# Rework of the FF1 block-product loop: evacuation, weight sums and residual-row staging moved to fixed places beside the multiplies

A Trainium2 kernel in Tile, reviewed for correctness before it was run.

## The reference

~~~python
import jax, jax.numpy as jnp
from jax import lax
import numpy as np
D_MODEL = 2048
BATCH = 1
SEQ = 512
DEPTH = 1
HEAD_DIM = 128
ATTN_WIDTH = D_MODEL // 2
ATTN_HEADS = ATTN_WIDTH // HEAD_DIM
POOL_WIDTH = D_MODEL // 2
POOL_WINDOWS = (2, 4, 8, 16)
POOL_GROUPS = len(POOL_WINDOWS)
POOL_GROUP_WIDTH = POOL_WIDTH // POOL_GROUPS
DILATED_PATTERNS = ((128, 1), (512, 4), (2048, 16))
SUB_BLOCK = 128
D_FF = 4 * D_MODEL
ROPE_THETA = 10000.0
LN_EPS = 1e-5
DEEPNORM_ALPHA = (2.0 * DEPTH) ** 0.25
DEEPNORM_BETA = (8.0 * DEPTH) ** -0.25
IN_SPLITS = (ATTN_WIDTH, 2 * ATTN_WIDTH, 3 * ATTN_WIDTH, 3 * ATTN_WIDTH + POOL_WIDTH,
             3 * ATTN_WIDTH + POOL_WIDTH + D_MODEL)
IN_WIDTH = 3 * ATTN_WIDTH + POOL_WIDTH + 2 * D_MODEL
kernel_name = "dilated_attn_pool_gated_hybrid_deepnorm"
def layer_norm(x, g, b):
    xf = x.astype(jnp.float32)
    mu = jnp.mean(xf, axis=-1, keepdims=True)
    var = jnp.mean(jnp.square(xf - mu), axis=-1, keepdims=True)
    return ((xf - mu) * lax.rsqrt(var + LN_EPS) * g.astype(jnp.float32) + b.astype(jnp.float32)).astype(x.dtype)
def rope(t, positions):
    half = HEAD_DIM // 2
    inv_freq = ROPE_THETA ** (-jnp.arange(half, dtype=jnp.float32) / half)
    ang = positions.astype(jnp.float32)[..., None] * inv_freq
    cos = jnp.cos(ang)[:, :, None, :]
    sin = jnp.sin(ang)[:, :, None, :]
    t1 = t[..., :half].astype(jnp.float32)
    t2 = t[..., half:].astype(jnp.float32)
    return jnp.concatenate([t1 * cos - t2 * sin, t2 * cos + t1 * sin], axis=-1).astype(t.dtype)
def dilated_window_attention(q, k, v, window, dilation):
    B, S, H, Dh = q.shape
    span = window // dilation
    blk = SUB_BLOCK
    assert span <= blk
    unit = dilation * blk
    s_pad = -(-S // unit) * unit
    m_len = s_pad // dilation
    nb = m_len // blk
    def to_blocks(t):
        t = jnp.pad(t, ((0, 0), (0, s_pad - S), (0, 0), (0, 0)))
        t = t.reshape(B, m_len, dilation, H, Dh).transpose(0, 2, 1, 3, 4)
        return t.reshape(B, dilation, nb, blk, H, Dh)
    def with_prev(t):
        prev = jnp.pad(t, ((0, 0), (0, 0), (1, 0), (0, 0), (0, 0), (0, 0)))[:, :, :-1]
        return jnp.concatenate([prev, t], axis=3)
    qb = to_blocks(q)
    kw = with_prev(to_blocks(k))
    vw = with_prev(to_blocks(v))
    s = jnp.einsum('brnqhd,brnkhd->brnhqk', qb, kw,
                   preferred_element_type=jnp.float32) * (HEAD_DIM ** -0.5)
    qi = jnp.arange(blk)[:, None]
    kj = jnp.arange(2 * blk)[None, :]
    dist = qi + blk - kj
    band = (dist >= 0) & (dist <= span)
    valid = band[None] & ((jnp.arange(nb)[:, None, None] > 0) | (kj >= blk)[None])
    s = jnp.where(valid[None, None, :, None], s, -jnp.inf)
    mx = jnp.max(s, axis=-1, keepdims=True)
    p = jnp.exp(s - mx)
    l = jnp.sum(p, axis=-1)
    o = jnp.einsum('brnhqk,brnkhd->brnqhd', p, vw.astype(jnp.float32))
    o = o / jnp.swapaxes(l, 3, 4)[..., None]
    lse = jnp.swapaxes(mx[..., 0] + jnp.log(l), 3, 4)
    o = o.reshape(B, dilation, m_len, H, Dh).transpose(0, 2, 1, 3, 4).reshape(B, s_pad, H, Dh)[:, :S]
    lse = lse.reshape(B, dilation, m_len, H).transpose(0, 2, 1, 3).reshape(B, s_pad, H)[:, :S]
    return o, lse
def pool_mixer(u, w_pool, pool_scale):
    B, S, _ = u.shape
    ug = u.reshape(B, S, POOL_GROUPS, POOL_GROUP_WIDTH)
    pooled = []
    for g, w in enumerate(POOL_WINDOWS):
        xg = ug[:, :, g].astype(jnp.float32)
        c = jnp.cumsum(xg, axis=1)
        c_lag = jnp.pad(c, ((0, 0), (w, 0), (0, 0)))[:, :S]
        count = jnp.minimum(jnp.arange(1, S + 1), w).astype(jnp.float32)[None, :, None]
        pooled.append((c - c_lag) / count - xg)
    p = jnp.stack(pooled, axis=2).astype(u.dtype)
    y = jnp.einsum('bsgc,gcd->bsgd', p, w_pool).reshape(B, S, POOL_WIDTH)
    return y * pool_scale
def setup_inputs(seed: int = 0) -> dict:
    key = jax.random.key(seed)
    ks = jax.random.split(key, 20)
    f32 = jnp.float32
    def nrm(k, shape, fan_in, gain=1.0):
        return jax.random.normal(k, shape, f32) * (gain * fan_in ** -0.5)
    x = jax.random.normal(ks[0], (BATCH, SEQ, D_MODEL), f32)
    positions = (jnp.arange(SEQ, dtype=jnp.int32)[None, :]
                 + jax.random.randint(ks[1], (BATCH, 1), 0, 1024, dtype=jnp.int32))
    w_in = jnp.concatenate([
        nrm(ks[2], (DEPTH, D_MODEL, 2 * ATTN_WIDTH), D_MODEL),
        nrm(ks[3], (DEPTH, D_MODEL, ATTN_WIDTH), D_MODEL, DEEPNORM_BETA),
        nrm(ks[4], (DEPTH, D_MODEL, POOL_WIDTH), D_MODEL),
        nrm(ks[5], (DEPTH, D_MODEL, 2 * D_MODEL), D_MODEL),
    ], axis=-1)
    w_pool = nrm(ks[6], (DEPTH, POOL_GROUPS, POOL_GROUP_WIDTH, POOL_GROUP_WIDTH), POOL_GROUP_WIDTH)
    pool_scale = 1.0 + 0.1 * jax.random.normal(ks[7], (DEPTH, POOL_WIDTH), f32)
    w_branch_attn = nrm(ks[8], (DEPTH, ATTN_WIDTH, D_MODEL), ATTN_WIDTH, DEEPNORM_BETA)
    w_branch_pool = nrm(ks[9], (DEPTH, POOL_WIDTH, D_MODEL), POOL_WIDTH, DEEPNORM_BETA)
    w_out = nrm(ks[10], (DEPTH, D_MODEL, D_MODEL), D_MODEL, DEEPNORM_BETA)
    ln_mix_g = 1.0 + 0.05 * jax.random.normal(ks[11], (DEPTH, D_MODEL), f32)
    ln_mix_b = 0.02 * jax.random.normal(ks[12], (DEPTH, D_MODEL), f32)
    w_ff1 = nrm(ks[13], (DEPTH, D_MODEL, D_FF), D_MODEL, DEEPNORM_BETA)
    w_ff2 = nrm(ks[14], (DEPTH, D_FF, D_MODEL), D_FF, DEEPNORM_BETA)
    ln_ff_g = 1.0 + 0.05 * jax.random.normal(ks[15], (DEPTH, D_MODEL), f32)
    ln_ff_b = 0.02 * jax.random.normal(ks[16], (DEPTH, D_MODEL), f32)
    return {"x": x, "positions": positions, "w_in": w_in, "w_pool": w_pool,
            "pool_scale": pool_scale, "w_branch_attn": w_branch_attn,
            "w_branch_pool": w_branch_pool, "w_out": w_out, "ln_mix_g": ln_mix_g,
            "ln_mix_b": ln_mix_b, "w_ff1": w_ff1, "w_ff2": w_ff2,
            "ln_ff_g": ln_ff_g, "ln_ff_b": ln_ff_b}
def reference(x, positions, w_in, w_pool, pool_scale, w_branch_attn, w_branch_pool, w_out,
              ln_mix_g, ln_mix_b, w_ff1, w_ff2, ln_ff_g, ln_ff_b):
    B, S, _ = x.shape
    for layer in range(DEPTH):
        h = x @ w_in[layer]
        q, k, v, u, gate_attn, gate_pool = jnp.split(h, IN_SPLITS, axis=-1)
        q = rope(q.reshape(B, S, ATTN_HEADS, HEAD_DIM), positions)
        k = rope(k.reshape(B, S, ATTN_HEADS, HEAD_DIM), positions)
        v = v.reshape(B, S, ATTN_HEADS, HEAD_DIM)
        outs, lses = [], []
        for window, dilation in DILATED_PATTERNS:
            o_g, lse_g = dilated_window_attention(q, k, v, window, dilation)
            outs.append(o_g)
            lses.append(lse_g)
        mix_w = jax.nn.softmax(jnp.stack(lses, axis=0), axis=0)
        o_attn = jnp.einsum('pbsh,pbshd->bshd', mix_w, jnp.stack(outs, axis=0))
        y_attn = o_attn.reshape(B, S, ATTN_WIDTH).astype(x.dtype) @ w_branch_attn[layer]
        y_pool = pool_mixer(u, w_pool[layer], pool_scale[layer]) @ w_branch_pool[layer]
        merged = jax.nn.sigmoid(gate_attn) * y_attn + jax.nn.sigmoid(gate_pool) * y_pool
        mix = merged @ w_out[layer]
        x = layer_norm(DEEPNORM_ALPHA * x + mix, ln_mix_g[layer], ln_mix_b[layer])
        f = jnp.square(jax.nn.relu(x @ w_ff1[layer])) @ w_ff2[layer]
        x = layer_norm(DEEPNORM_ALPHA * x + f, ln_ff_g[layer], ln_ff_b[layer])
    return x
_drawn_inputs = setup_inputs
def setup_inputs(seed=0):
    import zlib
    import numpy as np
    out = dict(_drawn_inputs(seed))
    spreads = {}
    factors = {'pool_scale': 4.09, 'w_branch_attn': 3.165, 'ln_mix_b': 2.89, 'ln_ff_b': 2.902}
    for name, (base, spread) in spreads.items():
        noise = np.random.default_rng([zlib.crc32(name.encode()), seed]).standard_normal(out[name].shape)
        drawn = base * np.exp(spread * noise) if base else spread * noise
        out[name] = __import__('jax').numpy.asarray(drawn.astype(out[name].dtype))
    for name, factor in factors.items():
        out[name] = (out[name] * factor).astype(out[name].dtype)
    return out
~~~

## The kernel before

This version passed the check below.

Parts that the change does not touch are left out, as marked.

~~~python
from contextlib import ExitStack
import numpy as np
import concourse.bass as bass
import concourse.tile as tile
from concourse import mybir
from concourse._compat import with_exitstack
F32 = mybir.dt.float32
F32R = mybir.dt.float32r
I32 = mybir.dt.int32
AF = mybir.ActivationFunctionType
OP = mybir.AluOpType
PSUM = bass.MemoryType.PSUM
P = 128
S = 512
DM = 2048
HD = 128
NH = 8
AW = 1024
PW = 1024
DFF = 8192
WINDOWS = (2, 4, 8, 16)
PATTERNS = ((128, 1), (512, 4), (2048, 16))
THETA = 10000.0
EPS = 1e-5
ALPHA = 2.0 ** 0.25
SCALE = HD ** -0.5
NEG = -3.0e38
TWO_PI = 2.0 * np.pi
KK = 2
T1, TE, T2, T4 = 3, 6, 8, 10
C_MADD, C_CNT, C_ID, C_RC, C_IF, C_W = 0, 512, 1024, 1152, 1216, 1217
C_KEEP = C_W - C_ID
def shape_constants():
    c = np.zeros((P, C_W), np.float32)
    q = np.arange(P)[:, None]
    for blk in range(4):
        dist = P * (3 - blk) + q - np.arange(P)[None, :]
        cnt = np.zeros((P, P), np.float32)
        for window, dilation in PATTERNS:
# ... lines 40 to 43 left out
    for g, w in enumerate(WINDOWS):
        c[:, C_RC + 16 * g:C_RC + 16 * g + 16] = 1.0 / np.minimum(np.arange(1, 17), w)
    half = HD // 2
    f = np.float64(THETA) ** (-np.arange(half, dtype=np.float64) / half)
    c[:, C_IF] = np.concatenate([f, f])
    return c
class Group:
    def __init__(self, w, nk, mode, act, evac, toks=(0, 4), side=()):
        self.w, self.nk, self.mode, self.act, self.evac = w, nk, mode, act, evac
        self.toks, self.side = toks, list(side)
        self.before = None
        self.ps = None
        self.order = (0, 1, 2, 3)
@with_exitstack
def decoder_layer(ctx: ExitStack, tc: tile.TileContext, x, xt, positions, w_in, w_pool, pool_scale,
                  w_branch_attn, w_branch_pool, w_out, ln_mix_g, ln_mix_b, w_ff1, w_ff2,
                  ln_ff_g, ln_ff_b, consts, vectors, out, h_parts, h_rest, y_norm, y_parts):
    nc = tc.nc
    G = ctx.enter_context(tc.tile_pool(name="G", bufs=1))
    PSs = ctx.enter_context(ExitStack())
    PS = PSs.enter_context(tc.tile_pool(name="PS", bufs=1, space=PSUM))
    ctx.enter_context(tc.manual_schedule())
    cst = G.tile([P, C_KEEP], F32, name="cst")
    vec = G.tile([P, 40], F32, name="vec")
    psc, gcol, bcol = vec[:, :8], vec[:, 8:24], vec[:, 24:40]
    nh = G.tile([P, 1], F32, name="nh")
    stats = G.tile([P, 4, 4, 6], F32, name="stats")
    mv = G.tile([P, 4, 4], F32, name="mv")
    ident = cst[:, :P]
    W_ADD = nc.gpsimd.tensor_tensor
    def split(dst_h, dst_l, src):
        nc.scalar.activation(dst_h, src, AF.Copy)
        nc.vector.tensor_tensor(dst_l, src, dst_h.bitcast(F32), op=OP.subtract)
    def act_tiles():
        return ([G.tile([P, 4, S], F32R, name="aH", bufs=4) for _ in range(4)],
                [G.tile([P, 4, S], F32R, name="aL", bufs=4) for _ in range(4)])
    groups, steps = [], []
    def add(*a, **k):
        g = Group(*a, **k)
        groups.append(g)
        return g
    raw, hi, lo = {}, {}, {}
    def load(i):
        if not isinstance(steps[i], tuple):
            return steps[i].load()
        g, k0 = steps[i]
        raw[i] = G.tile([P, KK, 512], F32, name="wr", bufs=3)
        nc.sync.dma_start(raw[i], g.w[k0 * P:(k0 + KK) * P, :].rearrange("(k p) n -> p k n", p=P))
    def load_k(i, k):
        g, k0 = steps[i]
        if k == 0:
            raw[i] = G.tile([P, KK, 512], F32, name="wr", bufs=3)
        nc.sync.dma_start(raw[i][:, k], g.w[(k0 + k) * P:(k0 + k + 1) * P, :])
    def split_w(i):
        if not isinstance(steps[i], tuple):
            return steps[i].split()
        hi[i] = G.tile([P, KK, 512], F32R, name="wh", bufs=3)
        lo[i] = G.tile([P, KK, 512], F32R, name="wl", bufs=3)
        split(hi[i], lo[i], raw.pop(i))
    def mult(i, mid):
        g, k0 = steps[i]
        t0, t1 = g.toks
        wh, wl = hi.pop(i), lo.pop(i)
        nb = 4 if g.mode == "ws" else t1 - t0
        if k0 == 0 and (g.mode == "ts" or t0 == 0):
            g.ps = [PS.tile([P, 512], F32, name="mm", bufs=6) for _ in range(nb)]
        for b in range(nb):
            if b == nb // 2:
                mid()
            for k in range(KK):
                ah, al = g.act(k0 + k)
                first, last = k0 + k == 0, k0 + k == g.nk - 1
                if g.mode == "ws":
                    c = slice(b * P, (b + 1) * P)
                    t = slice(t0 * P, t1 * P)
                    o = g.ps[b][:, t]
                    pairs = ((wh[:, k, c], ah[:, t]), (wh[:, k, c], al[:, t]), (wl[:, k, c], ah[:, t]))
                else:
                    t = slice((t0 + b) * P, (t0 + b + 1) * P)
                    o = g.ps[b]
                    pairs = ((ah[:, t], wh[:, k, :]), (ah[:, t], wl[:, k, :]), (al[:, t], wh[:, k, :]))
                for j, (l, r) in enumerate(pairs):
                    nc.tensor.matmul(o, l, r, start=first and j == 0, stop=last and j == 2)
    pos = [0, 0, 0]
    late = []
    def more():
        fill(pos[1] - 2)
# ... lines 131 to 140 left out
    def emit(gs):
        for g in gs:
            n = g.nk // KK
            side = list(g.side)
            if g.before is not None:
                g.before()
            for s in range(n):
# ... lines 148 to 151 left out
                def mid():
                    if late:
                        late.pop(0)()
                    for f in now:
                        (f[0] if isinstance(f, tuple) else f)()
                mult(i, mid)
                pos[2] += 1
                if s == n - 1:
                    for b in g.order[:len(g.ps)]:
                        g.evac(b, g.ps[b])
                for f in now:
                    if isinstance(f, tuple):
# ... lines 164 to 167 left out
    L1 = L1s.enter_context(tc.tile_pool(name="L1", bufs=1))
    masks = L1.tile([P, C_ID], F32, name="masks")
    xs = []
    for c in range(4):
        xs.append(L1.tile([P, 4, 512], F32, name="xs", tag=f"mg{c}"))
# ... lines 173 to 187 left out
    def u_evac(n):
        def f(b, p):
            if b % 2 == 0:
                uu[2 * n + b // 2] = TA[0].tile([P, 2, S], F32, name="uu", bufs=2)
# ... lines 192 to 194 left out
    def wpool_load():
        wp["r"] = L1.tile([P, 4, 2, 256], F32, name="wpr", tag="mg0")
        wp["h"] = L1.tile([P, 4, 2, 256], F32R, name="wph", tag="mg1")
        wp["l"] = L1.tile([P, 4, 2, 256], F32R, name="wpl", tag="mg2")
# ... lines 199 to 203 left out
    def pool_sum(g):
        u = uu[g]
        s, m = u, 1
        while m < WINDOWS[g]:
            d = TA[0].tile([P, 2, S], F32, name="ss", bufs=2)
# ... lines 209 to 212 left out
    def pool_diff(g):
# ... lines 214 to 221 left out
        hl = L1.tile([P, 2, 2, S], F32R, name="phl", tag="mg3")
        split(hl[:, 0], hl[:, 1], d)
        pooled[g] = (hl[:, 0], hl[:, 1])
    def pool_map(g):
        h, l = pooled.pop(g)
        for b in range(2):
            p = PS.tile([P, S], F32, name="tp" if b else "sc", bufs=1)
# ... lines 229 to 234 left out
            ypH[e] = L1.tile([P, S], F32R, name="ypH", tag=f"q{e}")
            ypL[e] = L1.tile([P, S], F32R, name="ypL", tag=f"k{e}")
# ... lines 237 to 239 left out
    def yp_evac(n):
        def f(b, p):
            if b == 0:
                mg[n] = L1.tile([P, 4, S], F32, name="mg", tag=f"mg{n}")
# ... lines 244 to 246 left out
    def rope_tables():
        pi = TB[0].tile([P, S], I32, name="pi")
        nc.sync.dma_start(pi, bass.AP(tensor=positions.tensor, offset=positions.offset, ap=[[0, P], [1, S]]))
        ang = TB[0].tile([P, S], F32, name="ang")
        nc.vector.tensor_copy(ang, pi)
        nc.vector.tensor_scalar(ang, ang, cst[:, C_IF - C_ID:C_IF - C_ID + 1], None, op0=OP.mult)
        n = TB[0].tile([P, S], F32, name="n")
# ... lines 254 to 262 left out
        sn = TB[0].tile([P, S], F32, name="sn")
        cs = TB[0].tile([P, S], F32, name="cs")
# ... lines 265 to 269 left out
    def rope_cos():
        hp = TB[0].tile([P, 1], F32, name="hp")
        nc.vector.memset(hp, float(np.pi / 2))
        nc.scalar.activation(rope["c"], rope["n"], AF.Sin, bias=hp, scale=-1.0)
    def qk_evac(dst, n, letter):
        def f(b, p):
            h = 4 * n + b
            dst[h] = L1.tile([P, S], F32, name=letter + "T", tag=f"{letter}{h}")
            a = TB[0].tile([P, S], F32, name="ra", bufs=2)
            r = TB[0].tile([P, S], F32, name="rb", bufs=2)
# ... lines 280 to 284 left out
    def v_evac(n):
        def f(b, p):
            if not vt:
                vt["v"] = L1.tile([P, 4, AW], F32, name="v")
# ... lines 289 to 291 left out
    def s1a(i):
        h, qb = divmod(i, 4)
        n = (qb + 1) * P
        p = PS.tile([P, S], F32, name="sc", bufs=1)
        nc.tensor.matmul(p[:, :n], qT[h][:, qb * P:(qb + 1) * P], kT[h][:, :n], start=True, stop=True)
        sm[i] = TC[0].tile([P, S], F32, name="sm", bufs=4)
        st[i] = TC[0].tile([P, 4], F32, name="st", bufs=4)
# ... lines 299 to 311 left out
    def s2(i):
        h, qb = divmod(i, 4)
        if qb == 0:
            pT[h] = TC[0].tile([P, 4, S], F32, name="pT")
        p = PS.tile([P, S], F32, name="tp", bufs=1)
# ... lines 317 to 321 left out
    def s3(h):
        p = PS.tile([P, S], F32, name="tp", bufs=1)
# ... lines 324 to 326 left out
        oH[h] = L1.tile([P, S], F32R, name="oH", tag=f"q{h}")
        oL[h] = L1.tile([P, S], F32R, name="oL", tag=f"k{h}")
        split(oH[h], oL[h], p)
    def attention(s):
# ... lines 331 to 337 left out
        def end():
            if 0 <= s - 3 < 32 and (s - 3) % 4 == 3:
                s3((s - 3) // 4)
        return mid, end
    def gp_evac(n):
        def f(b, p):
            g = TC[0].tile([P, S], F32, name="sg", bufs=2)
# ... lines 345 to 348 left out
    def ga_evac(n):
        def f(b, p):
            if b == 0:
                sA[n] = TC[0].tile([P, 4, S], F32, name="sA", tag="pT", bufs=1)
            nc.scalar.activation(sA[n][:, b, :], p, AF.Sigmoid)
        return f
    mH, mL = [None] * 4, [None] * 4
    def ba_evac(n):
        def f(b, p):
# ... lines 358 to 360 left out
    def m_split(n):
        def f():
            mH[n] = G.tile([P, 4, S], F32R, name="aH", bufs=4)
            mL[n] = G.tile([P, 4, S], F32R, name="aL", bufs=4)
# ... lines 365 to 370 left out
    def o_evac(n, t0):
        def f(b, p):
            t = t0 + b
            a = acc[t][:, n * 512:(n + 1) * 512]
            nc.vector.scalar_tensor_tensor(a, a, ALPHA, p, op0=OP.mult, op1=OP.add)
            nc.vector.bn_stats(stats[:, t, n, :], a)
        return f
    def ln_stat(t):
        nc.vector.bn_aggr(mv[:, t, 0:2], stats[:, t])
        nc.vector.tensor_scalar(mv[:, t, 2:3], mv[:, t, 1:2], EPS, None, op0=OP.add)
        nc.gpsimd.tensor_tensor(mv[:, t, 3:4], mv[:, t, 2:3], nh, op=OP.pow)
    yH, yL = mH, mL
    def ln1_norm(t0):
        for t in (t0, t0 + 1):
            ln_stat(t)
        for t in (t0, t0 + 1):
            nc.vector.tensor_scalar(acc[t], acc[t], mv[:, t, 0:1], mv[:, t, 3:4],
                                    op0=OP.subtract, op1=OP.mult)
            nc.gpsimd.dma_start(y_norm[t], acc[t])
    yr, sums = {}, {}
    RAW = {"11": "t11", "12": "t10", "21": "t1", "22": "t12"}
    SUM = {"P1": ("t7", "t8"), "P2": ("t9", "t12"), "P4": ("t11", "t6")}
    def ln1_t(t0, j):
        half, k0 = t0 // 2, 2 * j % 8
        who = str(half + 1) + str(j // 4 + 1)
        if k0 == 0:
            yr[who] = L2["p"].tile([P, 8, 256], F32, name="yr", tag=RAW[who])
        p = PS.tile([P, 2, 2 * P], F32, name="sc" if j % 2 else "tp", bufs=1)
# ... lines 399 to 403 left out
        for e in range(2):
            k = 2 * j + e
            nc.scalar.activation(y[:, e], p[:, e], AF.Identity, bias=bcol[:, k:k + 1], scale=gcol[:, k:k + 1])
        c = slice(2 * j % 4, 2 * j % 4 + 2)
        t = slice(t0 * P, (t0 + 2) * P)
        split(yH[j // 2][:, c, t], yL[j // 2][:, c, t], y)
    def ln1_side(t0):
        return [lambda: ln1_norm(t0)] + [lambda j=j: ln1_t(t0, j) for j in range(8)]
    def y_add(out, a, b, op):
        nc.vector.tensor_tensor(yr[out], yr[a], yr[b], op=op)
    def y_sum(name, src):
        h = L2["p"].tile([P, 8, 256], F32R, name="ysH", tag=SUM[name][0])
        l = L2["p"].tile([P, 8, 256], F32R, name="ysL", tag=SUM[name][1])
        if name == "P2":
            nc.scalar.activation(h, yr[src], AF.Copy, scale=-1.0)
            nc.vector.scalar_tensor_tensor(l, yr[src], -1.0, h.bitcast(F32), op0=OP.mult, op1=OP.subtract)
        else:
            split(h, l, yr[src])
        sums[name] = (h, l)
    def y_sums():
        return [lambda: (y_add("22", "22", "21", OP.subtract), y_sum("P1", "22")),
                lambda: (y_add("21", "11", "21", OP.subtract), y_add("11", "11", "22", OP.add)),
                lambda: (y_add("12", "11", "12", OP.subtract), y_sum("P2", "11")),
                lambda: y_sum("P4", "12")]
    def y_p3():
        for c in range(2):
            split(yH[c][:, :, 256:], yL[c][:, :, 256:], yr["21"][:, 4 * c:4 * c + 4])
    def y_rows(t, n):
        c = slice(n * 512, (n + 1) * 512)
        v, g, b = low["u"][:, 1], low["g"][:, 0], low["g"][:, 1]
        tt = nc.gpsimd.tensor_tensor
        nc.gpsimd.dma_start(v, y_norm[t, :, c])
        nc.gpsimd.dma_start(g, bcast(ln_mix_g, c))
        nc.gpsimd.dma_start(b, bcast(ln_mix_b, c))
        tt(v, v, g, op=OP.mult)
        tt(v, v, b, op=OP.add)
        nc.gpsimd.tensor_scalar(v, v, ALPHA, None, op0=OP.mult)
        if t >= 2 and n % 2:
            nc.gpsimd.dma_start(g, y_parts[t - 2, :, c])
            tt(v, v, g, op=OP.subtract)
        nc.gpsimd.dma_start(y_parts[t, :, c], v)
    def yact(k):
        return yH[k // 4][:, k % 4, :], yL[k // 4][:, k % 4, :]
    R = {}
    def h_parts_out(g, j):
        r = R[g][:, j]
        for d, x0, x1, op in ((4, 0, 2, OP.add), (5, 4, 1, OP.subtract), (6, 1, 0, OP.subtract), (7, 3, 5, OP.subtract)):
            nc.vector.tensor_tensor(r[:, d], r[:, x0], r[:, x1], op=op)
        h = L2["p"].tile([P, 7, 256], F32R, name="hpH", tag="t10")
        split(h, r[:, 1:], r[:, 1:])
        for e, v in enumerate((h.bitcast(F32), r[:, 1:])):
            nc.gpsimd.dma_start(h_parts[g // 2, e, :, :, 2 * (g % 2) + j].rearrange("s p f -> p s f"), v)
    def h_plain_out(g):
        h = L2["p"].tile([P, 2, 4, 256], F32R, name="hpH", tag="t10")
        r = R[g][:, :, :4]
        split(h, r, r)
        for j in range(2):
            for e, v in enumerate((h[:, j].bitcast(F32), r[:, j])):
                nc.gpsimd.dma_start(h_rest[e, :, :, 2 * (g % 2) + j], v)
    def h_out(g):
        return [lambda: h_parts_out(g, 0), lambda: h_parts_out(g, 1)] if g < 14 else [lambda: h_plain_out(g)]
    def h_rows(g):
        R[g] = L2["p"].tile([P, 2, 8, 256], F32, name="hpR", tag="R")
    def ff1_evac(g):
        def f(b, p):
            if g not in R:
                h_rows(g)
            t = R[g][:, b % 2, 2 * (b // 2):2 * (b // 2) + 2]
            nc.scalar.activation(t, p, AF.Relu)
            nc.scalar.activation(t, t, AF.Square)
            if b == 3:
                late.extend(h_out(g))
        return f
    ORDER = ("M1", "M5", "M6", "M3", "M7", "M2", "M4")
    FACTORS = {"M1": ("11", "11"), "M5": ("P1", "11"), "M6": ("P2", "11"), "M3": ("P4", "22"), "M7": ("P3", "12"),
               "M2": ("12", "21"), "M4": ("22", "11")}
    low = {}
    def yblock(who, k):
        if who in sums:
            return tuple(v[:, k] for v in sums[who])
        if who == "P3":
            who = "21"
        c, t = 2 * (int(who[1]) - 1) + k // 4, slice(256 * (int(who[0]) - 1), 256 * int(who[0]))
        return yH[c][:, k % 4, t], yL[c][:, k % 4, t]
    class FUnit:
        def __init__(self, g):
            self.g, self.b, self.tag, self.next, self.after = g, {}, {}, None, {}
        def get(self, role):
            self.b[role] = L2["p"].tile([P, 8, 256], F32, name="w1", tag=self.tag[role])
            k, c0 = int(role[0]) - 1, self.g * 512 + (int(role[1]) - 1) * 256
            nc.sync.dma_start(self.b[role], w_ff1[k * 1024:(k + 1) * 1024, c0:c0 + 256].rearrange("(a p) n -> p a n", p=P))
        def give(self, role, new):
            self.next.tag[new] = self.tag[role]
            self.next.get(new)
    class FPiece:
        def __init__(self, unit, j):
            self.u, self.j, self.what = unit, j, ORDER[j // 2]
        def load(self):
            pass
        def split(self):
            u, j, b = self.u, self.j, self.u.b
            self.h = G.tile([P, 4, 256], F32R, name="wh", bufs=3)
            self.l = G.tile([P, 4, 256], F32R, name="wl", bufs=3)
            split(self.h, self.l, b[FACTORS[self.what][1]][:, 4 * (j % 2):4 * (j % 2) + 4])
            add = lambda o, i: W_ADD(b[o], b[o], b[i], op=OP.add)
            if j == 1:
                add("11", "12")
            elif j == 3:
                add("11", "22")
            elif j == 5:
                add("11", "21")
            elif j == 6:
                add("12", "22")
            if j in (7, 9, 11, 13):
                u.give(("22", "12", "21", "11")[j // 2 - 3], u.order[j // 2 - 3])
        def mult(self):
            u, what = self.u, self.what
            if self.j % 2 == 0 and what in ("M1", "M5", "M2"):
                u.ps = getattr(u, "ps", {}) | {what: PS.tile([P, 512], F32, name="mm", bufs=6)}
            p = u.ps[{"M3": "M5", "M2": "M2", "M5": "M5"}.get(what, "M1")]
            for n in range(2):
                o = p[:, n * 256:(n + 1) * 256]
                for k in range(4):
                    ah, al = yblock(FACTORS[what][0], 4 * (self.j % 2) + k)
                    wh, wl = (v[:, k, n * P:(n + 1) * P] for v in (self.h, self.l))
                    for i, (l, r) in enumerate(((wh, ah), (wh, al), (wl, ah))):
                        first = what in ("M1", "M5", "M2") and self.j % 2 + n + k + i == 0
                        nc.tensor.matmul(o, l, r, start=first, stop=self.j % 2 == 1 and k == 3 and i == 2,
                                         skip_group_check=True)
            if self.j % 2:
                self.evac(p)
        def evac(self, p):
            u, what = self.u, self.what
            v = p.rearrange("p (n t) -> p n t", n=2)
            m1, m5, u2 = low["m"][:, 0], low["m"][:, 1], low["u"][:, 0]
            w = lambda t: t.rearrange("p (n t) -> p n t", n=2)
            if what == "M3":
                h_rows(u.g)
            block = lambda slot: R[u.g][:, :, slot]
            tt, act = nc.vector.tensor_tensor, nc.scalar.activation
            slot = {"M3": 2, "M7": 3, "M2": 0, "M4": 1}.get(what)
            if what == "M1":
                act(m1, p, AF.Copy)
            elif what == "M5":
                act(m5, p, AF.Copy, scale=-1.0)
            elif what == "M6":
                act(u2, p, AF.Copy, scale=-1.0)
            elif what == "M3":
                tt(block(slot), w(u2), v, op=OP.subtract)
            elif what == "M7":
                tt(block(slot), w(m5), v, op=OP.subtract)
            elif what == "M2":
                tt(block(slot), w(m1), v, op=OP.add)
            if slot is not None:
                act(block(slot), v if what == "M4" else block(slot), AF.Relu)
            if what == "M4":
                act(R[u.g][:, :, :4], R[u.g][:, :, :4], AF.Square)
                late.extend(h_out(u.g))
    MO = (("11", 1), ("21", 3), ("22", 7), ("11", 4), ("E", 6), ("22", 5), ("21", 2))
    HOP = ("t7", "t8", "t9", "t12", "t11", "t6", "R")
    hop, part, PS2 = {}, {}, [None]
    seeded = {1: (2, 0), 2: (2, 512), 6: (0, 0), 3: (0, 512)}
    def h_load(c, m):
        v = L2["p"].tile([P, 2, 4, 256], F32R, name="hop", tag=HOP[m])
        for e in range(2):
            nc.gpsimd.dma_start(v[:, e], h_parts[c, e, MO[m][1] - 1])
        hop[m] = v
    def w_rows(c, k):
        return w_ff2[c * 1024:(c + 1) * 1024].rearrange("(a k b p) n -> k p a b n", a=2, k=2, b=2)[k]
    class Unit:
        def __init__(self, c, u):
            self.c, self.u, self.b, self.tag, self.next = c, u, {}, {}, None
        def get(self, role):
            self.b[role] = L2["p"].tile([P, 4, 512], F32, name="w2", tag=self.tag[role])
            if role != "E":
                k, n = int(role[0]) - 1, int(role[1]) - 1
                c0 = self.u * 1024 + n * 512
                for a in range(2):
                    nc.sync.dma_start(self.b[role][:, 2 * a:2 * a + 2], w_rows(self.c, k)[:, a, :, c0:c0 + 512])
        def give(self, role, new):
            if self.next is None:
                spare.append(self.tag[role])
            else:
                self.next.tag[new] = self.tag[role]
                if new != "E":
                    self.next.get(new)
    class Piece:
        def __init__(self, unit, j):
# ... lines 592 to 594 left out
        def split(self):
            u, j = self.u, self.j
            b = u.b
            m, half = divmod(j, 2)
            self.h = G.tile([P, KK, 512], F32R, name="wh", bufs=3)
            self.l = G.tile([P, KK, 512], F32R, name="wl", bufs=3)
            split(self.h, self.l, b[MO[m][0]][:, 2 * half:2 * half + 2])
            tt = nc.vector.tensor_tensor
            if j == T1:
                tt(b["11"], b["12"], b["11"], op=OP.subtract)
            if j == TE:
                u.get("E")
                tt(b["E"], b["22"], b["12"], op=OP.subtract)
            if j == max(T1, TE):
                u.give("12", "11")
            if j == T2:
                tt(b["22"], b["22"], b["11"], op=OP.subtract)
            if j == max(T2, 7):
                u.give("11", "21")
            if j == T4:
                tt(b["21"], b["21"], b["22"], op=OP.subtract)
            if j == 9:
                u.give("E", "22")
            elif j == 11:
                u.give("22", "12")
            elif j == 13:
                u.give("21", "E")
        def mult(self):
            u, (m, half) = self.u, divmod(self.j, 2)
            if half == 0:
                u.ps = PS2[0].tile([P, 2, 512], F32, name="pp", bufs=4)
            a = hop[m]
            for t in range(2):
                for k in range(KK):
                    q = 2 * half + k
                    s = slice(t * P, (t + 1) * P)
                    ah, al = a[:, 0, q, s], a[:, 1, q, s]
                    for j, (l, r) in enumerate(((ah, self.h[:, k]), (ah, self.l[:, k]), (al, self.h[:, k]))):
                        nc.tensor.matmul(u.ps[:, t], l, r, start=q + j == 0, stop=q == 3 and j == 2)
            if half:
                p = part[u.u, m]
                if u.c == 0 and m not in seeded:
                    nc.scalar.activation(p, u.ps, AF.Copy)
                else:
                    nc.vector.tensor_tensor(p, p, u.ps, op=OP.add)
                if u.u == 1 and u.c < 6:
                    h_load(u.c + 1, m)
                elif u.u == 1:
                    tail_load(m)
    spare, rest, rows = [], {}, {}
    def bcast(v, c=slice(0, DM)):
        return bass.AP(tensor=v.tensor, offset=v.offset + c.start, ap=[[0, P], [1, c.stop - c.start]])
    def tail_load(m):
        if m < 4:
            rest[m] = L2["p"].tile([P, 2, 4, 256], F32R, name="hop", tag=HOP[m])
            for e in range(2):
                nc.gpsimd.dma_start(rest[m][:, e], h_rest[e, :, m])
        elif m < 6:
            rest[m] = L2["p"].tile([P, DM], F32, name="ln", tag=HOP[m])
            nc.gpsimd.dma_start(rest[m], bcast(ln_ff_g if m == 4 else ln_ff_b))
    class Last:
        def __init__(self, j):
            self.n, self.k, self.a = j // 4, j // 2 % 2, j % 2
            self.ring = j < 8 or j > 12
        def load(self):
            self.r = G.tile([P, KK, 512], F32, name="wr", bufs=3)
            nc.sync.dma_start(self.r, w_rows(7, self.k)[:, self.a, :, self.n * 512:(self.n + 1) * 512])
        def mult(self, t, o):
            op = rest[2 * self.k + t // 2]
            s = slice(t % 2 * P, (t % 2 + 1) * P)
# ... lines 665 to 670 left out
        def split(self):
            if self.ring:
                self.h = G.tile([P, KK, 512], F32R, name="wh", bufs=3)
                self.l = G.tile([P, KK, 512], F32R, name="wl", bufs=3)
            else:
                v = L2["p"].tile([P, 2, KK, 512], F32R, name="wk", tag=spare.pop(0))
                self.h, self.l = v[:, 0], v[:, 1]
            split(self.h, self.l, self.r)
    def combine(u):
        def f(m, a, b):
            return lambda: nc.vector.tensor_tensor(part[u, m], part[u, a], part[u, b], op=OP.add)
        return [f(5, 0, 5), f(4, 5, 4), f(2, 2, 5), f(2, 2, 3), f(6, 6, 4), f(3, 3, 4), f(1, 1, 0)]
    def block(t, n):
        return rows[n // 2, t // 2][:, t % 2, n % 2]
    def last_add(t, n, p):
# ... lines 686 to 697 left out
    OFF = {"q": 0, "k": AW, "v": 2 * AW, "u": 3 * AW, "ga": 3 * AW + PW, "gp": 3 * AW + PW + DM}
    def win(name, n):
        return cols(w_in, OFF[name] + n * 512)
    U = [add(win("u", n), 16, "ws", xact, u_evac(n)) for n in range(2)]
    V = [add(win("v", n), 16, "ts", xact, v_evac(n)) for n in range(2)]
    Bp = [add(cols(w_branch_pool, n * 512), 8, "ws", lambda k: (ypH[k], ypL[k]), yp_evac(n)) for n in range(4)]
    Q = [add(win("q", n), 16, "ws", xact, qk_evac(qT, n, "q")) for n in range(2)]
    K = [add(win("k", n), 16, "ws", xact, qk_evac(kT, n, "k")) for n in range(2)]
    GP = [add(win("gp", n), 16, "ws", xact, gp_evac(n)) for n in range(4)]
    GB = []
    for n in range(4):
        GB.append(add(win("ga", n), 16, "ws", xact, ga_evac(n)))
        GB.append(add(cols(w_branch_attn, n * 512), 8, "ws", lambda k: (oH[k], oL[k]), ba_evac(n)))
    mact = lambda k: (mH[k // 4][:, k % 4, :], mL[k // 4][:, k % 4, :])
    O = [add(cols(w_out, n * 512), 16, "ts", mact, o_evac(n, 0)) for n in range(3)]
    O += [add(cols(w_out, 1536), 16, "ts", mact, o_evac(3, t0), toks=(t0, t0 + 2)) for t0 in (0, 2)]
    F = [add(cols(w_ff1, 0), 16, "ws", yact, lambda b, p: None, toks=(0, 2)),
         add(cols(w_ff1, 0), 16, "ws", yact, ff1_evac(0), toks=(2, 4))]
    funits = [FUnit(g) for g in range(1, 16)]
    for g in F:
        g.order = (0, 2, 1, 3)
    units = [Unit(c, u) for c in range(7) for u in range(2)]
    for a, b in zip(units, units[1:]):
        a.next = b
    for a, b in zip(funits, funits[1:] + units[:1]):
        a.next = b
        a.order = ("11", "12", "22", "21") if b is not units[0] else ("11", "21", "22", "12")
    funits[0].tag = {"11": "t0", "12": "t2", "22": "t3", "21": "t1"}
    units[0].tag = {"E": "t10"}
    fpieces = [FPiece(u, j) for u in funits for j in range(14)]
    pieces = [Piece(u, j) for u in units for j in range(14)]
    for g in groups:
        for k in range(0, g.nk, KK):
            steps.append((g, k))
    ends = [Last(j) for j in range(16)]
    steps += fpieces + pieces + ends
    TA, TB, TC = [None], [None], [None]
# ... lines 735 to 745 left out
    warm = L1.tile([P, 512], mybir.dt.bfloat16, name="warm", tag="q0")
    nc.vector.memset(warm, 0.0)
    p = PS.tile([P, 512], F32, name="mm", bufs=6)
    for i in range(8):
        nc.tensor.matmul(p, warm[:, :P], warm, start=True, stop=True)
    hi[0] = G.tile([P, KK, 512], F32R, name="wh", bufs=3)
    lo[0] = G.tile([P, KK, 512], F32R, name="wl", bufs=3)
    for k in range(KK):
        x_split(k, 1)
        split(hi[0][:, k], lo[0][:, k], raw[0][:, k])
    raw.pop(0)
    x_split(2, 2)
    pos[1] = 1
    def x_next(k):
        x_split(k, 2)
        if k < 12:
            x_load(k + 4, 2)
    U[0].side = [lambda k=k: x_next(k) for k in range(4, 16, 2)]
    U[0].side += [lambda: nc.sync.dma_start(vec, vectors), lambda: (nc.sync.dma_start(cst, consts[:, C_ID:]), wpool_load())]
    with tc.tile_pool(name="TA", bufs=1) as TA[0]:
        U[1].side = [wpool_split]
        for g in range(4):
            (U[1], V[0])[g // 2].side += [lambda g=g: pool_sum(g), lambda g=g: pool_diff(g), lambda g=g: pool_map(g)]
        emit(U)
        emit(V)
        emit(Bp[:1])
    with tc.tile_pool(name="TB", bufs=1) as TB[0]:
        Bp[2].side = [rope_tables, lambda: nc.sync.dma_start(masks, consts[:, :C_ID]), rope_sin, rope_cos]
        emit(Bp[1:])
        emit(Q + K)
    with tc.tile_pool(name="TC", bufs=1) as TC[0]:
        at = [lambda: None] + [attention(s) for s in range(36)]
        for n in range(4):
            GP[n].side = at[8 * n:8 * n + 8]
# ... lines 780 to 788 left out
    L2["p"] = L2s.enter_context(tc.tile_pool(name="L2", bufs=1))
    for t in range(4):
        acc.append(L2["p"].tile([P, DM], F32, name="acc", tag=f"t{t}"))
    def x_rows(t, n):
        c = slice(n * 512, (n + 1) * 512)
        nc.scalar.dma_start(acc[t][:, c], yv[:, t, c])
    for n in range(4):
        O[n].side = [lambda t=t, n=n: x_rows(t, n) for t in range(4)]
    l0, l2 = ln1_side(0), ln1_side(2)
    nop = lambda: None
    O[4].side = [l0[0], nop, nop] + l0[1:6]
    F[0].side = [(l2[0], l0[6]), l0[7], l0[8]] + l2[1:6]
    F[1].side = l2[6:9] + y_sums() + [nop]
    F[1].side[2] = lambda: (l2[8](), funits[0].get("11"))
    F[1].side[3] = lambda f=F[1].side[3]: (f(), funits[0].get("12"), funits[0].get("22"))
    emit(O)
    emit(F[:1])
    F[1].ps = F[0].ps
    emit(F[1:])
    low["m"], low["u"], low["g"] = (G.tile([P, 2, 512], F32, name="low", tag="wr", bufs=3) for _ in range(3))
    chunks = [(t, n) for n in range(4) for t in (0, 2, 1, 3)]
    for p in fpieces:
        fill(pos[2])
        if late:
            late.pop(0)()
        if p.u is funits[0] and p.j == 0:
            y_p3()
            funits[0].get("21")
        p.mult()
        pos[2] += 1
        if p.j == 2 and chunks:
            y_rows(*chunks.pop(0))
        elif p.j == 8 and chunks and p.u.g < 8:
            y_rows(*chunks.pop(0))
        if p.u is funits[-1] and p.j in (3, 5, 7, 13):
            for m in {3: (0, 1), 5: (2, 3), 7: (4, 5), 13: ()}[p.j]:
                h_load(0, m)
    PSs.close()
    PS2[0] = ctx.enter_context(tc.tile_pool(name="PS2", bufs=1, space=PSUM))
    late.append(lambda: h_load(0, 6))
    tiles = [G.tile([P, 2, 2, 512], F32, name="part", tag="aH" if i < 4 else "aL", bufs=4) for i in range(7)]
    for u in range(2):
        for i, (a, b) in enumerate(((1, 2), (6, 3))):
            part[u, a], part[u, b] = tiles[2 * u + i][:, :, 0], tiles[2 * u + i][:, :, 1]
            rows[u, 1 - i] = tiles[2 * u + i]
        part[u, 0], part[u, 4], part[u, 5] = tiles[4 + u][:, 0], tiles[4 + u][:, 1], tiles[6][:, u]
        for m, (t, c) in seeded.items():
            c += u * 1024
            nc.sync.dma_start(part[u, m], y_parts[t:t + 2, :, c:c + 512].rearrange("t p c -> p t c"))
    for p in pieces:
        fill(pos[2])
        if late:
            late.pop(0)()
        p.mult()
        pos[2] += 1
    late.extend(combine(0) + combine(1))
    at0 = pos[2] + 5
    for n in range(2):
        ps = [PS2[0].tile([P, 2, 512], F32, name="pp", bufs=4) for _ in range(2)]
        for g in ends[4 * n:4 * n + 4]:
            fill(pos[2])
            for t in range(4):
                g.mult(t, ps[t // 2][:, t % 2])
                if late:
                    late.pop(0)()
            pos[2] += 1
            if n == 1:
                fill(2 * pos[2] - at0)
        for T in range(2):
            v = rows[0, T][:, :, n]
            nc.vector.tensor_tensor(v, v, ps[T], op=OP.add)
        for t in range(4):
            late.append(lambda t=t, n=n: nc.vector.bn_stats(stats[:, t, n, :], block(t, n)))
    for t in range(4):
        ps = [PS2[0].tile([P, 2, 512], F32, name="pp", bufs=4) for _ in range(2)]
        for g in ends[8:]:
            if t == 0:
                fill(pos[2])
                pos[2] += 1
                if late:
                    late.pop(0)()
            g.mult(t, ps[g.n - 2][:, 0])
            if g is ends[11]:
                late.append(lambda t=t, p=ps[0]: last_add(t, 2, p))
            elif late and g is not ends[15]:
                late.pop(0)()
        while late:
            late.pop(0)()
        last_add(t, 3, ps[1])
        ln_out(t)
_INS = ["x", "xt", "positions", "w_in", "w_pool", "pool_scale", "w_branch_attn", "w_branch_pool", "w_out",
        "ln_mix_g", "ln_mix_b", "w_ff1", "w_ff2", "ln_ff_g", "ln_ff_b"]
def kernel(**inputs):
    import concourse.bacc as bacc
# ... lines 883 to 885 left out
    def give(name, a):
        a = np.ascontiguousarray(a)
        arrays[f"in_{name}"] = a
        args.append(nc.dram_tensor(f"in_{name}", a.shape, mybir.dt.from_np(a.dtype), kind="ExternalInput").ap())
    for name in _INS:
        give(name, np.asarray(inputs["x"])[0].T if name == "xt" else np.asarray(inputs[name])[0])
    give("consts", shape_constants())
    give("vectors", np.concatenate([np.asarray(inputs[n])[0].reshape(-1, P).T
                                    for n in ("pool_scale", "ln_mix_g", "ln_mix_b")], axis=1))
    args.append(nc.dram_tensor("out_0", (S, DM), F32, kind="ExternalOutput").ap())
    args.append(nc.dram_tensor("h_parts", (7, 2, 7, P, 4, 256), F32, kind="Internal").ap())
    args.append(nc.dram_tensor("h_rest", (2, P, 4, 4, 256), F32, kind="Internal").ap())
    args.append(nc.dram_tensor("y_norm", (4, P, DM), F32, kind="Internal").ap())
    args.append(nc.dram_tensor("y_parts", (4, P, DM), F32, kind="Internal").ap())
# ... lines 900 to 904 left out
~~~

## The change

The change takes PSUM evacuation, part of the weight-block sums and the hidden-state sums out of `FPiece.evac`, `FPiece.split` and the `late` queue, and residual-row preparation from behind `p.mult()` in the loop over `fpieces`. A new function, `beside(u, j, last)`, gives each of them a fixed place in a unit's 14 pieces. GpSimd adds become VectorE adds, cut into halves, and row staging is split into a load, a compute step and an optional remainder. The aim is to keep GpSimd, VectorE and ScalarE from stalling the TensorE stream.

~~~diff
--- before.py
+++ after.py
@@ -69,9 +69,8 @@
     nh = G.tile([P, 1], F32, name="nh")
     stats = G.tile([P, 4, 4, 6], F32, name="stats")
     mv = G.tile([P, 4, 4], F32, name="mv")
     ident = cst[:, :P]
-    W_ADD = nc.gpsimd.tensor_tensor
     def split(dst_h, dst_l, src):
         nc.scalar.activation(dst_h, src, AF.Copy)
         nc.vector.tensor_tensor(dst_l, src, dst_h.bitcast(F32), op=OP.subtract)
     def act_tiles():
@@ -427,29 +426,36 @@
                 lambda: y_sum("P4", "12")]
     def y_p3():
         for c in range(2):
             split(yH[c][:, :, 256:], yL[c][:, :, 256:], yr["21"][:, 4 * c:4 * c + 4])
+    def y_load(t, n):
+        c = slice(n * 512, (n + 1) * 512)
+        nc.gpsimd.dma_start(low["u"][:, 1], y_norm[t, :, c])
+        nc.gpsimd.dma_start(low["g"][:, 0], bcast(ln_mix_g, c))
+        nc.gpsimd.dma_start(low["g"][:, 1], bcast(ln_mix_b, c))
     def y_rows(t, n):
         c = slice(n * 512, (n + 1) * 512)
         v, g, b = low["u"][:, 1], low["g"][:, 0], low["g"][:, 1]
-        tt = nc.gpsimd.tensor_tensor
-        nc.gpsimd.dma_start(v, y_norm[t, :, c])
-        nc.gpsimd.dma_start(g, bcast(ln_mix_g, c))
-        nc.gpsimd.dma_start(b, bcast(ln_mix_b, c))
-        tt(v, v, g, op=OP.mult)
-        tt(v, v, b, op=OP.add)
-        nc.gpsimd.tensor_scalar(v, v, ALPHA, None, op0=OP.mult)
+        stt = nc.vector.scalar_tensor_tensor
+        stt(v, v, ALPHA, g, op0=OP.mult, op1=OP.mult)
+        stt(v, b, ALPHA, v, op0=OP.mult, op1=OP.add)
         if t >= 2 and n % 2:
             nc.gpsimd.dma_start(g, y_parts[t - 2, :, c])
-            tt(v, v, g, op=OP.subtract)
+            return lambda: y_rest(t, c)
+        nc.gpsimd.dma_start(y_parts[t, :, c], v)
+    def y_rest(t, c):
+        v, g = low["u"][:, 1], low["g"][:, 0]
+        nc.vector.tensor_tensor(v, v, g, op=OP.subtract)
         nc.gpsimd.dma_start(y_parts[t, :, c], v)
     def yact(k):
         return yH[k // 4][:, k % 4, :], yL[k // 4][:, k % 4, :]
     R = {}
+    def h_sums(g, which):
+        r = R[g]
+        for d, x0, x1, op in ((4, 0, 2, OP.add), (5, 4, 1, OP.subtract), (6, 1, 0, OP.subtract), (7, 3, 5, OP.subtract))[which]:
+            nc.vector.tensor_tensor(r[:, :, d], r[:, :, x0], r[:, :, x1], op=op)
     def h_parts_out(g, j):
         r = R[g][:, j]
-        for d, x0, x1, op in ((4, 0, 2, OP.add), (5, 4, 1, OP.subtract), (6, 1, 0, OP.subtract), (7, 3, 5, OP.subtract)):
-            nc.vector.tensor_tensor(r[:, d], r[:, x0], r[:, x1], op=op)
         h = L2["p"].tile([P, 7, 256], F32R, name="hpH", tag="t10")
         split(h, r[:, 1:], r[:, 1:])
         for e, v in enumerate((h.bitcast(F32), r[:, 1:])):
             nc.gpsimd.dma_start(h_parts[g // 2, e, :, :, 2 * (g % 2) + j].rearrange("s p f -> p s f"), v)
@@ -460,9 +466,12 @@
         for j in range(2):
             for e, v in enumerate((h[:, j].bitcast(F32), r[:, j])):
                 nc.gpsimd.dma_start(h_rest[e, :, :, 2 * (g % 2) + j], v)
     def h_out(g):
-        return [lambda: h_parts_out(g, 0), lambda: h_parts_out(g, 1)] if g < 14 else [lambda: h_plain_out(g)]
+        if g >= 14:
+            return {2: lambda: h_plain_out(g)}
+        return {2: lambda: h_sums(g, slice(0, 2)), 3: lambda: h_sums(g, slice(2, 4)),
+                5: lambda: h_parts_out(g, 0), 7: lambda: h_parts_out(g, 1)}
     def h_rows(g):
         R[g] = L2["p"].tile([P, 2, 8, 256], F32, name="hpR", tag="R")
     def ff1_evac(g):
         def f(b, p):
@@ -470,10 +479,8 @@
                 h_rows(g)
             t = R[g][:, b % 2, 2 * (b // 2):2 * (b // 2) + 2]
             nc.scalar.activation(t, p, AF.Relu)
             nc.scalar.activation(t, t, AF.Square)
-            if b == 3:
-                late.extend(h_out(g))
         return f
     ORDER = ("M1", "M5", "M6", "M3", "M7", "M2", "M4")
     FACTORS = {"M1": ("11", "11"), "M5": ("P1", "11"), "M6": ("P2", "11"), "M3": ("P4", "22"), "M7": ("P3", "12"),
                "M2": ("12", "21"), "M4": ("22", "11")}
@@ -486,13 +493,21 @@
         c, t = 2 * (int(who[1]) - 1) + k // 4, slice(256 * (int(who[0]) - 1), 256 * int(who[0]))
         return yH[c][:, k % 4, t], yL[c][:, k % 4, t]
     class FUnit:
         def __init__(self, g):
-            self.g, self.b, self.tag, self.next, self.after = g, {}, {}, None, {}
+            self.rest = None
+            self.g, self.b, self.tag, self.next, self.ps, self.out = g, {}, {}, None, {}, h_out(g)
         def get(self, role):
             self.b[role] = L2["p"].tile([P, 8, 256], F32, name="w1", tag=self.tag[role])
             k, c0 = int(role[0]) - 1, self.g * 512 + (int(role[1]) - 1) * 256
             nc.sync.dma_start(self.b[role], w_ff1[k * 1024:(k + 1) * 1024, c0:c0 + 256].rearrange("(a p) n -> p a n", p=P))
+        def sum(self, role, other, half):
+            c = slice(4 * half, 4 * half + 4)
+            nc.vector.tensor_tensor(self.b[role][:, c], self.b[role][:, c], self.b[other][:, c], op=OP.add)
+        def done(self):
+            if self.ps:
+                nc.scalar.activation(R[self.g][:, :, 1], self.ps["M1"].rearrange("p (n t) -> p n t", n=2), AF.Relu)
+                nc.scalar.activation(R[self.g][:, :, :4], R[self.g][:, :, :4], AF.Square)
         def give(self, role, new):
             self.next.tag[new] = self.tag[role]
             self.next.get(new)
     class FPiece:
@@ -504,23 +519,14 @@
             u, j, b = self.u, self.j, self.u.b
             self.h = G.tile([P, 4, 256], F32R, name="wh", bufs=3)
             self.l = G.tile([P, 4, 256], F32R, name="wl", bufs=3)
             split(self.h, self.l, b[FACTORS[self.what][1]][:, 4 * (j % 2):4 * (j % 2) + 4])
-            add = lambda o, i: W_ADD(b[o], b[o], b[i], op=OP.add)
-            if j == 1:
-                add("11", "12")
-            elif j == 3:
-                add("11", "22")
-            elif j == 5:
-                add("11", "21")
-            elif j == 6:
-                add("12", "22")
-            if j in (7, 9, 11, 13):
-                u.give(("22", "12", "21", "11")[j // 2 - 3], u.order[j // 2 - 3])
+            if self.what in ("M1", "M5"):
+                u.sum("11", "12" if self.what == "M1" else "22", j % 2)
         def mult(self):
             u, what = self.u, self.what
             if self.j % 2 == 0 and what in ("M1", "M5", "M2"):
-                u.ps = getattr(u, "ps", {}) | {what: PS.tile([P, 512], F32, name="mm", bufs=6)}
+                u.ps[what] = PS.tile([P, 512], F32, name="mm", bufs=6)
             p = u.ps[{"M3": "M5", "M2": "M2", "M5": "M5"}.get(what, "M1")]
             for n in range(2):
                 o = p[:, n * 256:(n + 1) * 256]
                 for k in range(4):
@@ -529,37 +535,53 @@
                     for i, (l, r) in enumerate(((wh, ah), (wh, al), (wl, ah))):
                         first = what in ("M1", "M5", "M2") and self.j % 2 + n + k + i == 0
                         nc.tensor.matmul(o, l, r, start=first, stop=self.j % 2 == 1 and k == 3 and i == 2,
                                          skip_group_check=True)
-            if self.j % 2:
-                self.evac(p)
-        def evac(self, p):
-            u, what = self.u, self.what
-            v = p.rearrange("p (n t) -> p n t", n=2)
-            m1, m5, u2 = low["m"][:, 0], low["m"][:, 1], low["u"][:, 0]
-            w = lambda t: t.rearrange("p (n t) -> p n t", n=2)
-            if what == "M3":
-                h_rows(u.g)
-            block = lambda slot: R[u.g][:, :, slot]
-            tt, act = nc.vector.tensor_tensor, nc.scalar.activation
-            slot = {"M3": 2, "M7": 3, "M2": 0, "M4": 1}.get(what)
-            if what == "M1":
-                act(m1, p, AF.Copy)
-            elif what == "M5":
-                act(m5, p, AF.Copy, scale=-1.0)
-            elif what == "M6":
-                act(u2, p, AF.Copy, scale=-1.0)
-            elif what == "M3":
-                tt(block(slot), w(u2), v, op=OP.subtract)
-            elif what == "M7":
-                tt(block(slot), w(m5), v, op=OP.subtract)
-            elif what == "M2":
-                tt(block(slot), w(m1), v, op=OP.add)
-            if slot is not None:
-                act(block(slot), v if what == "M4" else block(slot), AF.Relu)
-            if what == "M4":
-                act(R[u.g][:, :, :4], R[u.g][:, :, :4], AF.Square)
-                late.extend(h_out(u.g))
+    def beside(u, j, last):
+        v = {m: p.rearrange("p (n t) -> p n t", n=2) for m, p in u.ps.items()}
+        m1, m5, u2 = low["m"][:, 0], low["m"][:, 1], low["u"][:, 0]
+        act = nc.scalar.activation
+        def block(slot, in0, in1, op):
+            nc.vector.tensor_tensor(R[u.g][:, :, slot], in0.rearrange("p (n t) -> p n t", n=2), in1, op=op)
+        def relu(a, b):
+            act(R[u.g][:, :, a:b], R[u.g][:, :, a:b], AF.Relu)
+        if j == 0:
+            last.done()
+        elif j == 2:
+            act(m1, u.ps["M1"], AF.Copy)
+        elif j == 4:
+            act(m5, u.ps["M5"], AF.Copy, scale=-1.0)
+            u.sum("12", "22", 0)
+        elif j == 6:
+            act(u2, u.ps["M1"], AF.Copy, scale=-1.0)
+            u.sum("12", "22", 1)
+            u.give("22", u.order[0])
+        elif j == 7:
+            u.give("12", u.order[1])
+            if chunks:
+                y_load(*chunks[0])
+        elif j == 8:
+            u.sum("11", "21", 0)
+        elif j == 9:
+            u.sum("11", "21", 1)
+            u.give("21", u.order[2])
+        elif j == 10:
+            h_rows(u.g)
+            block(2, u2, v["M5"], OP.subtract)
+            block(3, m5, v["M1"], OP.subtract)
+        elif j == 11:
+            u.give("11", u.order[3])
+            relu(2, 4)
+            if chunks:
+                u.rest = y_rows(*chunks.pop(0))
+        elif j == 12:
+            block(0, m1, v["M2"], OP.add)
+        elif j == 13:
+            relu(0, 1)
+        if j == 3 and last.rest:
+            last.rest()
+        if j in last.out:
+            last.out[j]()
     MO = (("11", 1), ("21", 3), ("22", 7), ("11", 4), ("E", 6), ("22", 5), ("21", 2))
     HOP = ("t7", "t8", "t9", "t12", "t11", "t6", "R")
     hop, part, PS2 = {}, {}, [None]
     seeded = {1: (2, 0), 2: (2, 512), 6: (0, 0), 3: (0, 512)}
@@ -806,24 +828,28 @@
     F[1].ps = F[0].ps
     emit(F[1:])
     low["m"], low["u"], low["g"] = (G.tile([P, 2, 512], F32, name="low", tag="wr", bufs=3) for _ in range(3))
     chunks = [(t, n) for n in range(4) for t in (0, 2, 1, 3)]
+    last = FUnit(0)
     for p in fpieces:
         fill(pos[2])
-        if late:
-            late.pop(0)()
+        beside(p.u, p.j, last)
         if p.u is funits[0] and p.j == 0:
             y_p3()
             funits[0].get("21")
+        if p.u is funits[1] and p.j in (0, 4):
+            (y_load(*chunks[0]) if p.j == 0 else y_rows(*chunks.pop(0)))
         p.mult()
         pos[2] += 1
-        if p.j == 2 and chunks:
-            y_rows(*chunks.pop(0))
-        elif p.j == 8 and chunks and p.u.g < 8:
-            y_rows(*chunks.pop(0))
-        if p.u is funits[-1] and p.j in (3, 5, 7, 13):
-            for m in {3: (0, 1), 5: (2, 3), 7: (4, 5), 13: ()}[p.j]:
+        if p.u is funits[-1] and p.j in (3, 5, 7):
+            for m in {3: (0, 1), 5: (2, 3), 7: (4, 5)}[p.j]:
                 h_load(0, m)
+        if p.j == 13:
+            last = p.u
+    last.done()
+    late.extend(last.out.values())
+    if last.rest:
+        late.append(last.rest)
     PSs.close()
     PS2[0] = ctx.enter_context(tc.tile_pool(name="PS2", bufs=1, space=PSUM))
     late.append(lambda: h_load(0, 6))
     tiles = [G.tile([P, 2, 2, 512], F32, name="part", tag="aH" if i < 4 else "aL", bufs=4) for i in range(7)]
~~~

## The check

The check is the build for the chip, then a run in the instruction-level simulator with its race detector on. The run must end, and the outputs must be finite and agree with the reference within bounds. The ways it can end:

A. it passes
B. a data race: two accesses to the same memory (SBUF, PSUM or DRAM) that nothing orders, a PSUM bank conflict among them
C. a semaphore race: a wait that different increments can meet, or an increment or clear that is not ordered with a wait and can change what the wait sees
D. deadlock or hang: instructions wait on each other for ever, whether the build finds the cycle, the simulator stops, or the run times out
E. NaN or inf turns up in an output or on the way
F. wrong values: finite, but they differ from the reference by more than the check allows
G. a read of memory that was never written or still holds another tile's data, or an access out of bounds
H. the build refuses the kernel: no space, an operand or instruction that the hardware rules do not allow, or a check of the builder such as low-precision accumulation
I. the chip stops the program with an error

## The review, before the run

The omitted body of `fill` is read as a lookahead of two: `fill(pos[2])` splits piece j+2 before `beside(j)` and `mult(j)`. The three `wh`/`wl` buffers and `fill(pos[1] - 2)` both fit this.

**Weight blocks: safe.**
- `11 += 12` and `11 += 22` follow the split of the same half, at pieces 0–3.
- `12 += 22` runs at trips 4 and 6. M7 splits `12` at trips 6 and 7, each time before `beside`, so half 0 is ready from trip 4 and half 1 from trip 6.
- `22` is given away at 6, after its last split (piece 7, trip 5) and its last sum.
- `12` is given away at 7, after piece 9 was split in that trip's `fill`.
- `21` goes at 9, after piece 11's split. `11` goes at 11, after piece 13's split.
- The next unit needs `11` and `12` at trip 12, and they were requested at 6 and 7.

**PSUM: safe.**
- `m1` is copied at 2, before M6 adds to that bank at 4. `m5` is copied at 4, before M3 at 6. `u2` is copied at 6, before M7 at 8.
- Slots 2 and 3 are formed at 10, before M4 at 12. Slot 0 is formed at 12, and slot 1 by `last.done()` at the next trip 0.
- Three `mm` tiles per unit, plus one carried over, fit six buffers. The final `last.done()` comes before `PSs.close()`.
- The `start` rule is unchanged. The Trainium skill's PSUM page says a first matmul clears the written bits of the whole bank, so the n=1 half still overwrites correctly.

**Hidden parts: safe.**
- `h_sums` runs at 2 and 3 and `h_parts_out` at 5 and 7. `h_rows` reuses tag `R` only at 10.
- `FUnit(0)` has an empty `ps`, so `done()` skips it, but its `out` still stores group 0.
- The last `h_plain_out` is queued before `h_load(0, 6)` takes `R`.

**Row arithmetic: safe.** The two `scalar_tensor_tensor` calls give ALPHA·v·g + ALPHA·b, as before.

**Residual rows: the doubtful place.** There are 16 chunks, in order t = 0, 2, 1, 3 for each n.
- Fifteen units pop one each at trip 11. `funits[1]` pops one more at trip 4; that is chunk 1, (2,0), which has no remainder, so its dropped return value is harmless.
- Unit k ≥ 1 therefore pops chunk k+1 at trip 11, and unit 14 pops chunk 15, which is (3,3).
- For t=3 and odd n, `y_rows` only loads the subtrahend and returns `lambda: y_rest(t, c)`. The store to `y_parts[3, :, 1536:2048]` is inside `y_rest`.
- Every other remainder runs at the next unit's trip 3. Unit 14 has no next unit, so the code does `late.append(last.rest)`.

`late` is next popped inside `for p in pieces`. Before that loop the seeds are issued: `nc.sync.dma_start(part[u, m], y_parts[t:t + 2, :, c:c + 512].rearrange(...))`. For u=1, m=2 the pair (2, 512) becomes c = 1536, so the DMA reads `y_parts[2:4, :, 1536:2048]`.

Row block 3 of that range has no earlier store anywhere in the program. It is stored only after `h_plain_out(15)` and then `y_rest` are popped, in the second trip of the pieces loop. Dependencies follow program order, so the store can at most wait for the read; it cannot supply it.

`y_parts` is an Internal DRAM tensor, and the simulator fills unwritten memory with NaN. So `part[1, 2]` starts with 128×512 NaNs. `tensor_tensor(p, p, u.ps, op=OP.add)` and `combine` then carry them towards the output. The old code finished each chunk's store inside `y_rows`, well before the seeds.

A race is less likely. The old cross-queue read of `y_parts` passed the detector, so these DRAM accesses appear to be tracked and the late store is ordered behind the read. Deadlock is unlikely: `low` is released early in the pieces loop, long before `Last.load` needs `wr`.

The place deserving least trust is the deferral of `last.rest` past the seed DMAs. Its root is a read before write; the open question is whether it surfaces as NaN or as a refused read.

Chances: A 4%, B 6%, C 1%, D 3%, E 46%, F 5%, G 32%, H 2%, I 1%.

Forecast: E

## The result

The version produced NaN or inf.

~~~text
NonfiniteError: y_parts has 65536 nan elements, 50%
~~~

## The repair

A later version passed the same check. Against the failing version:

~~~diff
--- before.py
+++ after.py
@@ -830,19 +830,19 @@
     low["m"], low["u"], low["g"] = (G.tile([P, 2, 512], F32, name="low", tag="wr", bufs=3) for _ in range(3))
     chunks = [(t, n) for n in range(4) for t in (0, 2, 1, 3)]
     last = FUnit(0)
     for p in fpieces:
         fill(pos[2])
         beside(p.u, p.j, last)
         if p.u is funits[0] and p.j == 0:
             y_p3()
             funits[0].get("21")
-        if p.u is funits[1] and p.j in (0, 4):
+        if p.u in funits[1:3] and p.j in (0, 4):
             (y_load(*chunks[0]) if p.j == 0 else y_rows(*chunks.pop(0)))
         p.mult()
         pos[2] += 1
         if p.u is funits[-1] and p.j in (3, 5, 7):
             for m in {3: (0, 1), 5: (2, 3), 7: (4, 5)}[p.j]:
                 h_load(0, m)
         if p.j == 13:
             last = p.u
     last.done()
~~~

## Why

**Cause.** The final residual chunk is stored to `y_parts` after the DMA that reads it. Three places combine to do this.

- `y_rows`, for t ≥ 2 and odd n, no longer stores. It does `return lambda: y_rest(t, c)`, and the store to `y_parts` sits inside `y_rest`.
- That remainder normally runs from the next unit, at `if j == 3 and last.rest:`.
- After the last unit there is no next unit, so the code does `late.append(last.rest)`. `late` is next popped inside `for p in pieces:`, which comes after the seed DMAs.

**Counting the chunks.** `chunks` holds 16 entries, with t in the order 0, 2, 1, 3 for each n.

- Each of the 15 units pops one at its trip 11, and `funits[1]` pops one more at trip 4.
- `funits[0]` takes chunk 0, and `funits[1]` takes chunks 1 and 2. From there `funits[k]` takes chunk k+1 at trip 11.
- `funits[14]`, the last unit, takes chunk 15, which is (3, 3). Here t ≥ 2 and n is odd, so the store is deferred.

While chunks remained, the old code popped at trip 2 of each unit and at trip 8 of units with `g < 8`. It was finished in the ninth unit and stored inside `y_rows`, so the problem could not arise.

**Order of events.**

1. The last unit loads, scales and shifts chunk 15. It starts the load of the subtrahend and returns the remainder.
2. After the loop the remainder is queued in `late`, behind `h_plain_out`.
3. The seed loop issues `nc.sync.dma_start(part[u, m], y_parts[t:t + 2, :, c:c + 512].rearrange("t p c -> p t c"))`. For u = 1 and m = 2, `seeded` gives (2, 512), so c = 1536 and the DMA reads `y_parts[2:4, :, 1536:2048]`.
4. Only then does the `pieces` loop reach `y_rest`.

**The message.** That DMA reads 2 × 128 × 512 = 131072 elements. Row block 2 was stored during unit 13's trip 3. Row block 3 had not been stored by then, which is 128 × 512 = 65536 NaN, exactly 50%. The other reads of `y_parts`, made by `y_rows`, cover 65536 elements each. Of the eight seed reads only this one covers chunk 15, so the message fits no other access.

**The repair.** It is one line: `if p.u in funits[1:3] and p.j in (0, 4):`. `funits[2]` now also takes an extra chunk, so from `funits[2]` on, `funits[k]` takes chunk k+2 at trip 11.

- Chunk 15 falls to `funits[13]`.
- Its `y_rest` runs at trip 3 of `funits[14]`, ahead of the seeds in program order.
- `funits[14]` finds `chunks` empty, so `last.rest` is None and the branch that appends to `late` does nothing.

This cures the fault: the store now precedes the read, and the run passed. The other lines shown in the repair are context.

The extra pops discard what `y_rows` returns. That is harmless because chunks 1 and 3 are (2, 0) and (3, 0), both with n = 0. By count, extending the slice to `funits[1:4]` would discard the remainder of (2, 1) and lose a store (not run). The trap in `late.append(last.rest)` remains in the source; the new count merely never reaches it. Calling `last.rest()` straight away, before the seeds, would also fix the order (not run).

**Not settled.** The message prints no instruction. The seed DMA is identified by the element counts and the code order.

## On a chip

Yes, going by the code: the seed would pick up whatever bytes lay in `y_parts[3, :, 1536:2048]`, because the store comes later in program order. The half of `part[1, 2]` seeded from there feeds rows 384–511, columns 1536–2047 of the sum, and the layer norm statistics would spread the error over all columns of those rows. What those DRAM bytes would hold on a chip is not shown.

## The review in hindsight

The review was right, in both cause and letter. The deciding step was to deal the 16 chunks out over the units and find that "unit 14 pops chunk 15, which is (3,3)". It then followed that chunk's store into `y_rest` and past the seed DMA, for which it worked out `y_parts[2:4, :, 1536:2048]`. It also computed "128×512 NaNs", the number in the message.

One detail came out earlier than written. The review let the NaN travel through `tensor_tensor` and `combine` "towards the output"; the message names `y_parts` itself with 50% NaN, which fits a check on the seed's source. That changes neither cause nor letter.

## What to carry to other kernels

When a store is split off into a deferred callback that the next loop iteration runs, count which item the last iteration receives, and see whether the drain after the loop comes before the first reader. A scheduler that orders accesses by program order makes a late store wait for an early read; it does not supply the data. Where a message counts over one access, the NaN count and percentage together suggest its size: here 65536 at 50% points to 131072 elements, the size of the eight seed reads, and the chunk count singled out one of them.
